# A change to a kernel

A Trainium2 kernel in Tile. Each change is traced through the code before it is run; then its result is given, and at the end why.

## The inputs

From the reference program:

~~~python
D_MODEL = 1024
BATCH = 1
SEQ = 2048
DEPTH = 1
GRID_W = 64
CTX_LEN = 256
MIX_WIDTH = D_MODEL
RG_WIDTH = MIX_WIDTH // 2
RG_BLOCKS = 8
RG_BLOCK = RG_WIDTH // RG_BLOCKS
RG_C = 8.0
CONV_W = 4
CONV_PAD_L = (CONV_W - 1) // 2
CONV_PAD_R = CONV_W - 1 - CONV_PAD_L
HG_WIDTH = MIX_WIDTH - RG_WIDTH
HG_HEAD = 128
HG_HEADS = HG_WIDTH // HG_HEAD
HG_CHUNK = 64
IN_SIZES = (RG_WIDTH, RG_WIDTH, HG_WIDTH, HG_WIDTH, HG_WIDTH, HG_WIDTH, HG_WIDTH)
N_IN = sum(IN_SIZES)
N_GROUPS = 4
EXPERTS_PER_GROUP = 8
N_EXPERTS = N_GROUPS * EXPERTS_PER_GROUP
TOP_K = 2
D_EXPERT = D_MODEL // 2
MOE_BLOCK = 256
ALPHA = (2.0 * DEPTH) ** 0.25
BETA = (8.0 * DEPTH) ** -0.25
LN_EPS = 1e-6
kernel_name = "hymba_rglru_hgrn2_hmoe_deepnorm_prefix"
~~~

The reference program's inputs, by name, type and shape:

~~~text
x: float32 [1, 2048, 1024]
c: float32 [1, 1024]
ctx: float32 [1, 256, 1024]
c_ctx: float32 [1024]
ada_w: float32 [1, 1024, 6144]
ada_b: float32 [1, 6144]
w_in: float32 [1, 1024, 3584]
rg_conv_w: float32 [1, 4, 512]
rg_conv_b: float32 [1, 512]
rg_gate_w: float32 [1, 2, 2, 8, 64, 64]
rg_gate_b: float32 [1, 2, 2, 512]
rg_lambda: float32 [1, 2, 512]
hg_lb_logits: float32 [2, 2, 512]
hg_norm_g: float32 [1, 512]
w_out: float32 [1, 1024, 1024]
ln1_g: float32 [1, 1024]
ln1_b: float32 [1, 1024]
router_g_w: float32 [1, 1024, 4]
router_g_b: float32 [1, 4]
router_e_w: float32 [1, 1024, 32]
router_e_b: float32 [1, 32]
exp_w1: float32 [1, 32, 1024, 512]
exp_w3: float32 [1, 32, 1024, 512]
exp_w2: float32 [1, 32, 512, 1024]
ln2_g: float32 [1, 1024]
ln2_b: float32 [1, 1024]
~~~

## The kernel

This version passes the check below. Parts that the changes do not touch are left out, as marked.

~~~python
from contextlib import ExitStack
import concourse.bass as bass
import concourse.tile as tile
from concourse import mybir
from concourse._compat import with_exitstack
from concourse.masks import make_identity
F32 = mybir.dt.float32
F32R = mybir.dt.float32r
I32 = mybir.dt.int32
U8 = mybir.dt.uint8
U32 = mybir.dt.uint32
AF = mybir.ActivationFunctionType
ALU = mybir.AluOpType
AX = mybir.AxisListType
PSUM = bass.MemoryType.PSUM
DRAM = bass.MemoryType.DRAM
D = 1024
L = 2048
LC = 256
W = 768
PASSES = ((256, 0), (0, 512), (0, 1280))
SPILL = 1280
KC = 8
NTILE = L // 128
ALPHA = 2.0 ** 0.25
EPS = 1e-6
FAR = -3.0e38
ASTAT = (1, 3, 5, 7, 9, 11, 13)
DADD = (3, 7, 11, 15)
LAG = 1
ROWS = [288] + [224] * 4 + [176] * 3 + [160] * 2 + [144] * 4 + [128] * 6 + [112] * 2 + [96] + [80] * 9
NOV = 30
PAST = 136
# ... lines 34 to 40 stand in the diff
    300fale 000lfae 500aelf 600leaf 100lfae 400alfe 200fale 101lefa 200alfe 220ealf 311ealf 311fale 310flae
    510aelf 610lefa 111lfae 500alfe 111fale 411lefa 210alfe 210ealf 311ealf 311fale 310flae 510aefl 610lefa
    111lfae 500alfe 211fale 412lefa 200alfe 210ealf 311ealf 311fale 310flae 510aelf 610lefa 102lfae 500lfae
    211fale 411lefa 210alfe 210ealf 311ealf 610eafl 211elaf 101lfea 301lfae 501elfa 420aefl 000efal 101lfea
    520lfea 510leaf 311elfa 501flae 300flae 601afel 610eafl 211elaf 101ealf 301lfae 501elfa 210aelf 300flea
    501lfea 520lfea 510leaf 311elaf 501flae 300flae 601elaf 610eafl 211elaf 601ealf 301lfae 501elaf 210aefl
    300feal 101lfea 520lfea 510afel 311elaf 601flae 300flae 601afel 610eafl 211elaf 101ealf 302lfae 501elfa
    200aefl 401efal 100lfea 520lfea 510leaf 311elaf 501flae 300flae 201afel 111fale 301ealf 100leaf 211alef
    501efla 200afle 401ealf 211afel 120afle 201efal 211aefl 010alfe 111fale 301ealf 111leaf 410alef 511fela
    200afle 411ealf 220lfae 220afle 601efal 211aefl 010alfe 111fale 300ealf 111leaf 211alef 511fela 200afle
    411ealf 211lfea 220afle 601efal 202aefl 010alfe 111fale 301ealf 110leaf 211fael 511fela 200alfe 411ealf
    120lfae 220afle 601efal 211aefl 010alfe 311fale 301flae 501afel 311flae 301eafl 304efal 300feal 310aelf
""".split()
RGX, RGG, HQ, HFF, HFB, HI, HG = (512 * i for i in range(7))
def cut(ap, off, dims):
    return bass.AP(tensor=ap.tensor, offset=ap.offset + off, ap=[list(ap.ap[0])] + [[s, n] for s, n in dims])
def rev(ap):
    (s, n) = ap.ap[-1]
    return bass.AP(tensor=ap.tensor, offset=ap.offset + s * (n - 1), ap=[list(ap.ap[0]), [-s, n]])
@with_exitstack
def hymba_kernel(ctx, tc, xT, ctxT, x, small, rows, ada_w, w_in, gate_w, w_out, router_w, w1, w3, w2, out):
    nc = tc.nc
    dve, act, pe, pool, sp = nc.vector, nc.scalar, nc.tensor, nc.gpsimd, nc.sync
    dram = ctx.enter_context(tc.tile_pool(name="dram", bufs=1, space=DRAM))
    modD = dram.tile([1, 4096], F32, name="modD")
    woD = dram.tile([D, D], F32, name="woD")
    oD = dram.tile([L, 512], F32, name="oD")
    hgD = dram.tile([512, L], F32, name="hgD")
    rgD = dram.tile([512, L], F32, name="rgD")
    qbD = dram.tile([4, 128, SPILL], F32, name="qbD")
    ubD = dram.tile([4, 128, SPILL], F32, name="ubD")
    sbD = dram.tile([4, 128, SPILL], F32, name="sbD")
    rsD = dram.tile([4, 2, 128, 4, W], F32, name="rsD")
    u2D = dram.tile([L + PAST, D], F32, name="u2D")
    accD = dram.tile([L + PAST, D], F32, name="accD")
    idxD = dram.tile([32 * LE, 2], I32, name="idxD")
    otD = dram.tile([1, 2 * (NOV + 2)], I32, name="otD")
    const = ctx.enter_context(tc.tile_pool(name="const", bufs=1))
    early = ctx.enter_context(ExitStack())
    big = ctx.enter_context(ExitStack())
    upool = early.enter_context(tc.tile_pool(name="upool", bufs=1))
    fk = early.enter_context(tc.tile_pool(name="fk", bufs=1))
    tmp = big.enter_context(tc.tile_pool(name="tmp", bufs=2))
    ca = big.enter_context(tc.tile_pool(name="ca", bufs=1))
    heads = ctx.enter_context(ExitStack())
    hgp = heads.enter_context(tc.tile_pool(name="hgp", bufs=1, side="right"))
    ident = const.tile([128, 128], F32, name="ident")
    make_identity(nc, ident)
    sm = ca.tile([128, 108], F32, name="sm")
    sp.dma_start(sm, small)
    cT = sm[:, 0:16].rearrange("p (k v) -> p k v", v=2)
    adab = sm[:, 16:32]
    convw = sm[:, 32:48].rearrange("p (t w) -> p t w", w=4)
    convb = sm[:, 48:52]
    gateb = sm[:, 52:68].rearrange("p (d g t) -> p d g t", d=2, g=2)
    lam = sm[:, 68:76].rearrange("p (d t) -> p d t", d=2)
    lbl = sm[:, 76:92].rearrange("p (l d h) -> p l d h", l=2, d=2)
    normg = sm[:, 92:96]
    psT = ctx.enter_context(tc.tile_pool(name="psT", bufs=2, space=PSUM))
    psP = early.enter_context(tc.tile_pool(name="psP", bufs=3, space=PSUM))
    psA = early.enter_context(tc.tile_pool(name="psA", bufs=2, space=PSUM))
    psO = early.enter_context(tc.tile_pool(name="psO", bufs=1, space=PSUM))
    start = ctx.enter_context(ExitStack())
    start.enter_context(tc.manual_schedule())
    lbc = ca.tile([128, 2, 4], F32, name="lbc")
    omlb = ca.tile([128, 2, 4], F32, name="omlb")
    rate = ca.tile([128, 2, 4], F32, name="rate")
    nrate = ca.tile([128, 2, 4], F32, name="nrate")
    sil = ca.tile([128, KC, 2], F32, name="sil")
# ... lines 110 to 197 left out
    def unit_fetch(c0):
        raw = upool.tile([128, KC, 128], F32, name="wr", tag="wr", bufs=NWR)
        sp.dma_start(raw, w_in[c0 // 128])
        return raw
    def unit_split(raw):
        hi = upool.tile([128, KC, 128], F32R, name="wh", tag="wh", bufs=2)
        lo = upool.tile([128, KC, 128], F32R, name="wl", tag="wl", bufs=2)
        split(hi, lo, raw)
        return hi, lo
    def split(hi, lo, raw, eng=dve):
        act.copy(hi, raw)
        eng.tensor_sub(lo, raw, hi.bitcast(F32))
    BLOCKS = [[(0, 256), (256, 512)], [(0, 384), (384, 384)], [(0, 384), (384, 384)]]
# ... lines 211 to 214 left out
    def fetch_u(p, bi, k, n, pl, tag, bufs):
        q0, x0 = PASSES[p]
        b0, bn = BLOCKS[p][bi]
        src = xT[:, x0 + b0 - q0:x0 + b0 - q0 + bn] if b0 >= q0 else ctxT[:, b0:b0 + bn]
        t = pl.tile([128, n, bn], F32, name="ur", tag=tag, bufs=bufs)
# ... lines 220 to 229 left out
    def mod_sum(n0, also=()):
        pr = psP.tile([128, 512], F32, name="pr", tag="pp")[:2, :]
        for k in range(0, KC, 2):
            aw = mod_fetch(n0, k)
            for kk in range(2):
                pe.matmul(pr, sil[:, k + kk, :], aw[:, kk, :], start=k + kk == 0, stop=k + kk == KC - 1)
# ... lines 236 to 276 left out
    def build_u(p, bi, raws):
        q0, x0 = PASSES[p]
        b0, bn = BLOCKS[p][bi]
        v = 0 if b0 >= q0 else 1
        def fetch(m):
            while len(raws) < min(m, KC):
# ... lines 283 to 285 left out
        uh = upool.tile([128, KC, bn], F32R, name="uh", tag=f"uh{bi}")
        ul = upool.tile([128, KC, bn], F32R, name="ul", tag=f"ul{bi}")
        u[p, bi] = uh, ul
        for k in range(KC):
            pool.tensor_scalar(raws[k], raws[k], sc1[k // 4][:, k % 4, v:v + 1], sh1[k // 4][:, k % 4, v:v + 1], op0=ALU.mult, op1=ALU.add)
            split(uh[:, k, :], ul[:, k, :], raws[k])
            fetch(k + 1 + NUR)
            yield
    def proj(w, u, n, between, mid=3):
        (wh, wl), (uh, ul) = w, u
        ps = psP.tile([128, 512], F32, name="pp", tag="pp")[:, :n]
        for k in range(KC):
            pe.matmul(ps, wh[:, k, :], uh[:, k, :], start=k == 0, stop=False)
            pe.matmul(ps, wh[:, k, :], ul[:, k, :], start=False, stop=False)
            pe.matmul(ps, wl[:, k, :], uh[:, k, :], start=False, stop=k == KC - 1)
# ... lines 301 to 303 left out
    def gated(nh):
# ... lines 305 to 307 left out
        for k in range(KC):
            raw = tmp.tile([128, 512], F32, name="wog", tag="mraw", bufs=1)
            sp.dma_start(raw, w_out[128 * k:128 * k + 128, s])
            yield
            pool.tensor_mul(raw, raw, g)
            pool.dma_start(woD[128 * k:128 * k + 128, s], raw)
            yield
    def mods():
        for g in range(8):
            acc = tmp.tile([128, 512], F32, name="macc", tag="macc", bufs=1)
            for k in range(KC):
                raw = tmp.tile([128, 512], F32, name="mraw", tag="mraw", bufs=1)
                sp.dma_start(raw, ada_w[128 * k:128 * k + 128, 2048 + 512 * g:2560 + 512 * g])
                yield
                if k == 0:
                    pool.tensor_scalar(acc, raw, sil[:, k, 0:1], None, op0=ALU.mult)
                else:
                    pool.tensor_scalar(raw, raw, sil[:, k, 0:1], None, op0=ALU.mult)
                    pool.tensor_add(acc, acc, raw)
                yield
            r = fk.tile([1, 512], F32, name="mr", tag="ev", bufs=3)
            sp.dma_start(r, rows[0:1, 512 * g:512 * g + 512])
            yield
            ps = psT.tile([128, 512], F32, name="pmr", tag="pt")
            pe.matmul(ps[0:1, :], ones[:, 0:1], acc, start=True, stop=True)
            dve.tensor_add(r, ps[0:1, :], r)
            sp.dma_start(modD[:, 512 * g:512 * g + 512], r)
            if g < 2:
                yield from gated(g)
    S = ca.tile([128, 4, 2, 128], F32, name="S")
    pool.memset(S, 0.0)
    fbs = ca.tile([128, 4, SPILL // 128], F32, name="fbs")
    class Head:
        def __init__(self, h, p):
            self.h, self.p = h, p
            self.F = fk.tile([128, 2, W], F32, name="F", tag="F", bufs=2)
            self.K = fk.tile([128, 2, W], F32, name="K", tag="K", bufs=2)
        def forget(self, d):
            F, K, h, dd = self.F, self.K, self.h, 1 - d
            def evac(ps, b0, bn):
                act.activation(F[:, d, b0:b0 + bn], ps, AF.Sigmoid)
                act.activation(K[:, d, b0:b0 + bn], ps, AF.Sigmoid, scale=-1.0)
                s = slice(b0, b0 + bn)
                dve.tensor_scalar(F[:, d, s], F[:, d, s], omlb[:, dd, h:h + 1], lbc[:, dd, h:h + 1], op0=ALU.mult, op1=ALU.add)
                dve.tensor_scalar(K[:, d, s], K[:, d, s], omlb[:, dd, h:h + 1], None, op0=ALU.mult)
            return evac
        def query(self, ps, b0, bn):
            if b0 == XBLOCKS[self.p][0][0]:
                self.q = hgp.tile([128, W], F32, name="q", tag="q")
            q = self.q[:, b0:b0 + bn]
            act.activation(q, ps, AF.Sigmoid)
            dve.tensor_mul(q, q, ps)
        def value(self, ps, b0, bn):
            if b0 == 0:
                self.vT = hgp.tile([128, W], F32, name="vT", tag="vT")
            act.copy(self.vT[:, b0:b0 + bn], ps)
        def turn_value(self):
            self.v = hgp.tile([128, NCH, 128], F32, name="v", tag="v", bufs=2)
            for c0 in (0, 3):
                pt = psT.tile([128, 4, 128], F32, name="pt", tag="pt")
                for c in range(3):
                    pe.transpose(pt[:, c, :], self.vT[:, 128 * (c0 + c):128 * (c0 + c) + 128], ident)
                act.copy(self.v[:, c0:c0 + 3, :], pt[:, :3, :])
        def gate(self, ps, b0, bn):
            q0, x0 = PASSES[self.p]
            g = fk.tile([128, 512], F32, name="hgt", tag="ev", bufs=3)[:, :bn]
# ... lines 374 to 380 stand in the diff
            c_x = q0 // 128
            nx = n - c_x
            groups = GROUPS[p]
            A = hgp.tile([128, n, 128], F32, name="A", tag="A")
            q = self.q
            k0 = hgp.tile([128, T], F32, name="k0", tag="km", bufs=3)
            dve.tensor_add(k0[:, q0:], K[:, 0, q0:], K[:, 1, q0:])
            Q = hgp.tile([128, 2, T], F32, name="Q", tag="Q")
            dve.tensor_tensor(Q[:, :, q0:], q[:, None, q0:].to_broadcast([128, 2, T - q0]), F[:, :, q0:], op=ALU.mult)
            yield
            for c0, m in groups:
                pa = psA.tile([128, 4, 128], F32, name="pa", tag="pa")
                for c in range(m):
                    s = slice(128 * (c0 + c), 128 * (c0 + c) + 128)
                    pe.matmul(pa[:, c, :], k0[:, s], q[:, s], start=True, stop=True)
                dve.tensor_tensor(A[:, c0:c0 + m, :], pa[:, :m, :], ident[:, None, :].to_broadcast([128, m, 128]), op=ALU.mult)
            for lv in range(7):
                b = 1 << lv
                nb = T // b
                xb = q0 // b
                km = hgp.tile([128, T], F32, name="km", tag="km", bufs=3)
                act.copy(cut(km, q0, [(2 * b, (nb - xb) // 2), (1, b)]), cut(K, T + q0, [(2 * b, (nb - xb) // 2), (1, b)]))
                act.copy(cut(km, q0 + b, [(2 * b, (nb - xb) // 2), (1, b)]), cut(K, q0 + b, [(2 * b, (nb - xb) // 2), (1, b)]))
                ka = cut(K, b, [(T - b, 2), (2 * b, nb // 2), (1, b)])
                dve.tensor_tensor(ka, ka, cut(F, 0, [(nb + 1, 2), (2, nb // 2), (0, b)]), op=ALU.mult)
                F2 = hgp.tile([128, 2, nb // 2], F32, name="F2", tag="F2" if lv % 2 == 0 else "F4")
                dve.tensor_tensor(F2, cut(F, 0, [(nb, 2), (2, nb // 2)]), cut(F, 1, [(nb, 2), (2, nb // 2)]), op=ALU.mult)
                yield
                for c0, m in groups:
                    pa = psA.tile([128, 4, 128], F32, name="pa", tag="pa")
                    for c in range(m):
                        s = 128 * (c0 + c)
                        pe.matmul(pa[:, c, :], km[:, s:s + 128], cut(Q, s, [(2 * b, 64 // b), (T + b, 2), (1, b)]), start=True, stop=True)
                    dve.copy_predicated(A[:, c0:c0 + m, :], masks[:, None, lv, :].to_broadcast([128, m, 128]), pa[:, :m, :])
                qa = cut(Q, q0, [(T + b, 2), (2 * b, (nb - xb) // 2), (1, b)])
                dve.tensor_tensor(qa, qa, cut(F, xb + 1, [(nb - 1, 2), (2, (nb - xb) // 2), (0, b)]), op=ALU.mult)
                F = F2
                if lv == 1:
                    self.turn_value()
            v = self.v
            if p < 2:
                sp.dma_start(qbD[h][:, x0:x0 + 128 * nx], Q[:, 0, q0:])
                dve.tensor_copy(fbs[:, h, x0 // 128:x0 // 128 + nx], F[:, 0, c_x:])
            Uf = hgp.tile([128, n, 128], F32, name="Uf", tag="km", bufs=3)
            Ub = hgp.tile([128, n, 128], F32, name="Ub", tag="km", bufs=3)
            for c0 in range(0, n, 2):
                pt = psT.tile([128, 2, 2, 128], F32, name="ptk", tag="pt")
                for d in range(2):
                    for c in range(2):
                        pe.transpose(pt[:, d, c, :], K[:, d, 128 * (c0 + c):128 * (c0 + c) + 128], ident)
                kT = fk.tile([128, 2, 2, 128], F32, name="kT", tag="ev", bufs=3)
                act.copy(kT, pt)
                yield
                pu = psT.tile([128, 2, 2, 128], F32, name="pu", tag="pt")
                for d in range(2):
                    for c in range(2):
                        pe.matmul(pu[:, d, c, :], kT[:, d, c, :], v[:, c0 + c, :], start=True, stop=True)
                act.copy(Ub[:, c0:c0 + 2, :], pu[:, 0])
                act.copy(Uf[:, c0:c0 + 2, :], pu[:, 1])
            S0 = [tmp.tile([128, 128], F32, name="S0", tag=f"S0{d}", bufs=1) for d in range(2)]
            keep = [hgp.tile([128, n, 128], F32, name="keep", tag=f"keep{d}") for d in range(2)]
            def chain(d, U, order):
                dve.tensor_copy(S0[d], S[:, h, d, :])
                st, cur = {}, S0[d]
                for c in order:
                    st[c] = cur
# ... lines 447 to 465 left out
            for c0, m in groups:
# ... lines 467 to 476 left out
                t0 = x0 + 128 * c0 - q0
                act.dma_start(oD[t0:t0 + 128 * m, 128 * h:128 * h + 128].rearrange("(c p) v -> p c v", p=128), o[:, :m, :])
# ... lines 479 to 494 left out
    class Lru:
        def __init__(self, t, p):
            self.t, self.p = t, p
        def conv(self, ps, b0, bn):
            t = self.t
            if b0 == 0:
# ... lines 501 to 504 left out
            xc = self.xc[:, b0:b0 + bn]
            row = 64 if b0 >= PASSES[self.p][0] else bn
# ... lines 507 to 515 left out
        def gates(self, b0, bn):
            t = self.t
            s = slice(b0, b0 + bn)
            for d in range(2):
                for g, dst in ((0, self.a(d)[:, s]), (1, self.u(d)[:, s])):
                    pg = psP.tile([128, 512], F32, name="pg", tag="pp")[:, :bn]
# ... lines 522 to 551 left out
        def gelu_in(self, ps, b0, bn):
            act.copy(self.st[:, 3, b0:b0 + bn], ps)
# ... lines 554 to 556 left out
        def back(self, a, u, hg=None, t0=None):
# ... lines 558 to 562 left out
            if hg is not None:
                dve.tensor_add(hb, hb, hg[0])
                dve.tensor_mul(hb, hb, hg[1])
                pool.dma_start(rgD[128 * t:128 * t + 128, t0:t0 + n], hb)
# ... lines 567 to 579 left out
            yield
            self.back(all4[:, 0, :n0], all4[:, 1, :n0], (all4[:, 2, :n0], all4[:, 3, :n0]), PASSES[0][1])
    slots = []
    def add(p, c0, blocks, evac, then=None):
        for i, (b0, bn) in enumerate(blocks):
            slots.append((p, c0, 0 if b0 == 0 else 1, b0, bn, evac, then if i == len(blocks) - 1 else None))
    scans, todo = [], []
    def plan(i, p):
        hd, lr = [], []
        c = 128 * i
        def head():
            if not hd:
                hd.append(Head(i, p))
            return hd[0]
        def lru():
            if not lr:
                lr.append(Lru(i, p))
            return lr[0]
        def start_scan():
            scans.append(head())
        def conv(ps, b0, bn):
            lru().conv(ps, b0, bn)
            todo.append(lambda: lru().gates(b0, bn))
        def middle():
            todo.append(lambda: lru().steps())
        def finish():
            todo.append(lambda: lru().gelu())
            todo.append(lambda: lru().close())
        def hgrn():
            add(p, HFF + c, BLOCKS[p], lambda ps, b0, bn: head().forget(1)(ps, b0, bn))
            add(p, HFB + c, BLOCKS[p], lambda ps, b0, bn: head().forget(0)(ps, b0, bn))
            add(p, HQ + c, XBLOCKS[p], lambda ps, b0, bn: head().query(ps, b0, bn))
            add(p, HI + c, BLOCKS[p], lambda ps, b0, bn: head().value(ps, b0, bn), start_scan)
        def rglru():
            add(p, RGX + c, BLOCKS[p], conv, middle)
            add(p, RGG + c, XBLOCKS[p], lambda ps, b0, bn: lru().gelu_in(ps, b0, bn), finish)
        def outgate():
            add(p, HG + c, XBLOCKS[p], lambda ps, b0, bn: head().gate(ps, b0, bn))
        return hgrn, rglru, outgate
    for p in range(3):
        parts = [plan(i, p) for i in range(4)]
        for hgrn, rglru, outgate in parts:
            hgrn()
            rglru()
            if p < 2:
                outgate()
        if p == 2:
            for part in parts:
                part[2]()
    for si in range(len(slots), 3, -1):
        a, b, c, d = slots[si - 4:si]
        turn = si == len(slots) or slots[si][0] != d[0] or (si - 4 > 0 and slots[si - 5][0] != a[0])
        if turn and [x[2] for x in (a, b, c, d)] == [0, 1, 0, 1]:
            slots[si - 4:si] = [a, c, b, d]
    units = []
    for sl in slots:
        if sl[:2] not in units:
            units.append(sl[:2])
    uses = [units.index(sl[:2]) for sl in slots]
    last_use = {n: si for si, n in enumerate(uses)}
    last_block = {}
    for si, sl in enumerate(slots):
        last_block[sl[0], sl[2]] = si
    wo = []
    def wo_places(parts):
        for n, tag in parts:
            hi, lo = (upool.tile([128, n, D], F32R, name="wo" + x, tag=tag % x, bufs=2 if n == 1 else 1) for x in "hl")
            for k in range(n):
                wo.append((hi[:, k, :], lo[:, k, :]))
    wraw = []
    def wo_fetch(m):
        while len(wraw) < min(m, KC):
            j = len(wraw)
            if j in (4, 5):
                wraw.append(upool.tile([128, D], F32, name="wr", tag="wr", bufs=2))
            else:
# ... lines 656 to 668 stand in the diff
        fill = []
        state = dict(scan=None)
        def split_to(m):
            while len(ws) < min(m, len(units)):
                ws.append(unit_split(raws[len(ws)]))
                fetch_to(len(ws) + NWR)
        def fetch_to(m):
            while len(raws) < min(m, len(units)):
                raws.append(unit_fetch(units[len(raws)][1]))
        def later():
            if todo:
                f = todo.pop(0)
                if callable(f):
                    f = f()
                if f is not None and next(f, 0) != 0:
                    todo.insert(0, f)
        def step():
            if state["scan"] is None and scans:
                state["scan"] = scans.pop(0).run()
            if state["scan"] is not None and next(state["scan"], 0) == 0:
                state["scan"] = None
        def filler(n=1):
            for _ in range(n):
                if fill and next(fill[0], 0) == 0:
                    fill.pop(0)
        done = []
        fetch_to(1 + NWR)
        for _ in build_u(0, 0, u00):
            pass
        for _ in build_u(0, 1, u01):
            pass
        mod, tables = mods(), init_tables()
        for si, (p, c0, bi, b0, bn, evac, then) in enumerate(slots):
            if si == 3:
                level_masks()
            n = uses[si]
            while fill and (p, bi) in [x for x, g in done if g in fill]:
                filler()
            split_to(n + 1)
            mid, now, after = (int(v) for v in TURNS[si][:3])
            def advance(m):
                for _ in range(m):
                    step()
            ps = proj(ws[n], u[p, bi], bn, lambda: advance(now), mid)
            fresh = []
            if p < 2:
                if last_block[p, 0] - 2 == si:
                    ahead = build_u(p + 1, 0, [])
                    next(ahead)
                if last_block[p, bi] == si:
# ... lines 719 to 725 stand in the diff
                if ch == 'e':
                    evac(ps, b0, bn)
                elif ch == 'f':
                    filler()
                elif ch == 'a':
                    advance(after)
                else:
                    later()
            filler(3)
            if then is not None:
                then()
            if p == 2 and last_block[p, bi] == si:
                wo_places([((3, "u%s0"), (1, "w%s")), ((4, "u%s1"),)][bi])
                if bi == 0:
                    fresh.append(wo_split())
            elif si < 5:
                next(tables, 0)
            elif not fill:
                next(mod, 0)
                if si % MODS[p] == 0:
                    next(mod, 0)
            filler()
            fill += fresh
            if si - len(slots) in EXTRA:
                later()
        for _ in mod:
            pass
        while state["scan"] is not None or scans or todo or fill:
            step()
            later()
            filler()
    project()
    start.close()
    heads.close()
    def rows_to(pl, name, lo, n=D, src=None):
        t = pl.tile([128, n], F32, name=name)
        act.dma_start(t, (rows if src is None else src)[0:1, lo:lo + n].to_broadcast([128, n]))
        return t
    def rstd_of(pl, var, n, scale, eng=dve):
        r = pl.tile([128, n], F32, name="rstd")
        eng.tensor_scalar(r, var, scale, EPS, op0=ALU.mult, op1=ALU.add)
        pool.tensor_tensor(r, r, nhalf[:, :n], op=ALU.pow)
        return r
    with ExitStack() as st:
        fl = st.enter_context(tc.tile_pool(name="fl", bufs=3, side="right"))
        big.close()
        fc = st.enter_context(tc.tile_pool(name="fc", bufs=1))
        fp = st.enter_context(tc.tile_pool(name="fp", bufs=2))
        fs = st.enter_context(tc.tile_pool(name="fs", bufs=2))
        st.enter_context(tc.manual_schedule())
        fk4 = [fk.tile([128, 2 * W], F32, name=n, tag=t, bufs=2) for n, t in (("sq", "F"), ("l1g", "K"), ("l1b", "F"), ("l2g", "K"))]
        l1g, l1b, l2g = (t[:, :D] for t in fk4[1:])
        l2b = fc.tile([128, D], F32, name="l2b")
        sc2 = fp.tile([128, D], F32, name="fu")
        rw = fk4[3][:, D:D + 40 * KC].rearrange("p (k e) -> p k e", e=40)
        rb = fc.tile([128, 40], F32, name="rb")
        def constants():
            pool.memset(rb[:, 4:8], FAR)
            pool.memset(rw[:, :, 4:8], 0.0)
            for t, src, lo in ((l1g, rows, 4096), (l1b, rows, 4096 + D), (l2g, modD, 2 * D), (l2b, modD, D), (rb[:, 0:4], rows, 4096 + 4 * D), (rb[:, 8:40], rows, 4100 + 4 * D)):
                n = t.shape[-1]
                sp.dma_start(t, src[0:1, lo:lo + n].to_broadcast([128, n]))
            rk = router_w.rearrange("(k p) e -> p k e", p=128)
            sp.dma_start(rw[:, :, 0:4], rk[:, :, 0:4])
            sp.dma_start(rw[:, :, 8:40], rk[:, :, 4:36])
        M, Y, U, E = {}, {}, {}, {}
        scattered = []
        spacer = fc.tile([1, 1], F32, name="spacer")
        def loads(i):
# ... lines 795 to 804 left out
            sp.dma_start(d["hg"], hgD[:, r0:r0 + 128].rearrange("(h p) t -> p h t", p=128))
            d["m"] = fl.tile([128, KC, 128], F32, name="fm", bufs=3)
            sp.dma_start(d["m"][:, 0:4, :], rgD[:, r0:r0 + 128].rearrange("(h p) t -> p h t", p=128))
            d["x"] = fp.tile([128, D], F32, name="fx", bufs=4)
# ... lines 809 to 820 left out
        def head_stat(i):
# ... lines 822 to 824 left out
            sq = fk4[0][:, D:D + 128]
# ... lines 826 to 832 left out
        def mixed(i):
# ... lines 834 to 838 left out
            mh = fp.tile([128, KC, 128], F32R, name="mh")
            ml = fp.tile([128, KC, 128], F32R, name="ml")
            act.copy(mh, d["m"])
            d["s"] = mh, ml
        def mixed_low(i):
# ... lines 844 to 846 left out
            d["r"] = fp.tile([128, D], F32, name="fr")
            d["bs"] = fs.tile([128, 2, 6], F32, name="bs")
        def outproj(i, nh, between):
# ... lines 850 to 852 left out
            ps = psP.tile([128, 512], F32, name="py", tag="pp")
            for k in range(KC):
                pe.matmul(ps, mh[:, k, :], wo[k][0][:, s], start=k == 0, stop=False)
                pe.matmul(ps, ml[:, k, :], wo[k][0][:, s], start=False, stop=False)
                pe.matmul(ps, mh[:, k, :], wo[k][1][:, s], start=False, stop=k == KC - 1)
# ... lines 858 to 873 left out
        def affine(i):
            r = M.pop(i)["r"]
            u2 = U[i] = fp.tile([128, D], F32, name="fu")
# ... lines 877 to 886 left out
        def turn_u(i):
            u2 = U.pop(i)
            uT = fp.tile([128, KC, 128], F32, name="uT", bufs=1)
# ... lines 890 to 895 left out
        def logits(i, k):
            if k == 0:
                E[i] = psA.tile([128, 40], F32, name="pl", tag="pa")
            pe.matmul(E[i], U[i][:, k, :], rw[:, k, :], start=k == 0, stop=k == KC - 1)
# ... lines 900 to 941 left out
            yield
            dve.reciprocal(wt[:, 0:1], c[:, 5:6])
            yield
            dve.tensor_scalar(wt[:, 1:2], wt[:, 0:1], c[:, 4:5], None, op0=ALU.mult)
        def count(i):
            ee, ho, both = E.pop(i)
            pc = psA.tile([128, 2, 32], F32, name="pc", tag="pa")
            pe.matmul(pc[:, 0, :], tri, both, start=True, stop=True)
            pe.matmul(pc[:, 1, :], ones, both, start=True, stop=True)
            E[i] = ee, ho, pc
        def place(i):
            ee, ho, pc = E.pop(i)
            pos = fs.tile([128, 32], F32, name="pos")
            dve.tensor_add(pos, pc[:, 0, :], base)
            dve.tensor_add(base, base, pc[:, 1, :])
            dve.tensor_tensor(ho, ho, pos[:, None, :].to_broadcast([128, 2, 32]), op=ALU.mult)
            sl = fs.tile([128, 2], F32, name="sl")
            dve.tensor_reduce(sl, ho, axis=AX.X, op=ALU.add)
            dve.scalar_tensor_tensor(dest[:, i, :], ee, float(LE), sl, op0=ALU.mult, op1=ALU.add)
            for k in range(2):
                pool.memset(spacer, 0.0)
                sc = pool.indirect_dma_start(out=idxD, out_offset=bass.IndirectOffsetOnAxis(ap=dest[:, i, k:k + 1], axis=0),
                                        in_=tok[:, i, k, :], in_offset=None)
                for other in scattered:
                    tc.declare_no_dep(sc.ins, other.ins, reason="every slot is one token's")
                scattered.append(sc)
        lead = fs.tile([128, 32], F32, name="lead", bufs=1)
        def choose():
            most = fs.tile([128, 8], F32, name="gm")
            which = fs.tile([128, 8], U32, name="gi")
            c = fs.tile([128, 8], F32, name="c")
            dve.max(most, base)
            dve.max_index(which, most, base)
            dve.tensor_copy(lead_e, which[0:1, 0:1])
            dve.tensor_copy(c[:, 0:1], which[:, 0:1])
            dve.tensor_scalar(lead, iota, c[:, 0:1], None, op0=ALU.is_equal)
            dve.scalar_tensor_tensor(base, lead, 128.0, base, op0=ALU.mult, op1=ALU.max)
            e = nc.values_load(lead_e[0:1, 0:1], engines=(mybir.EngineType.SP,), min_val=0, max_val=31)
            sp.dma_start(lead_ix, idxD[bass.ds(e * LE, 128), :])
            X = upool.tile([128, D], F32, name="X0", tag="wr", bufs=2)
            pool.indirect_dma_start(out=X, out_offset=None, in_=u2D, in_offset=bass.IndirectOffsetOnAxis(ap=lead_ix[:, 0:1], axis=0))
            return e, X
        def turn_lead(X):
            pts = []
            for k0 in (0, 4):
                pt = psT.tile([128, 4, 128], F32, name="ptx", tag="pt")
                for k in range(4):
                    pe.transpose(pt[:, k, :], X[:, 128 * (k0 + k):128 * (k0 + k) + 128], ident)
                pts.append(pt)
            return pts
        def ranks():
            key, cmp, oh = (fs.tile([32, 32], F32, name=n, bufs=1) for n in ("key", "cmp", "oh"))
            kcol = fs.tile([32, 1], F32, name="kcol", bufs=1)
            dve.scalar_tensor_tensor(key, base[:32], 32.0, iota[:32], op0=ALU.mult, op1=ALU.subtract)
            dve.scalar_tensor_tensor(key, lead[:32], float(1 << 20), key, op0=ALU.mult, op1=ALU.add)
            dve.tensor_mul(cmp, key, ident[:32, :32])
            dve.tensor_reduce(kcol, cmp, axis=AX.X, op=ALU.add)
            dve.tensor_scalar(cmp, key, kcol, None, op0=ALU.is_gt)
            dve.tensor_reduce(rank, cmp, axis=AX.X, op=ALU.add)
            dve.tensor_scalar(oh, iota[:32], rank, None, op0=ALU.is_equal)
            pt = psA.tile([128, 64], F32, name="ptt", tag="pa")
            pe.matmul(pt[0:1, :32], ecol, oh, start=True, stop=True)
            dve.tensor_copy(etab[0:1], pt[0:1, :32])
        order = [12, 11, 10, 15, 14, 13] + list(range(9, -1, -1))
        LEAD = NTILE - 3
        at = lambda j, f: f(order[j]) if 0 <= j < NTILE else None
# ... lines 1008 to 1013 stand in the diff
            def between0(k):
                if k == 2:
                    at(j - 2, turn_u)
            def between1(k):
                if k == 1:
                    at(j - 3, count)
                at(j - 2, lambda i: logits(i, k))
            at(j - 1, lambda i: post(i, 1))
            at(j - 1, stats1)
            for _ in range(3):
                next(top, 0)
            if on:
                outproj(order[j], 0, between0)
            else:
                between0(2)
            if j == 0:
                dve.tensor_scalar(sc2, l2g, 1.0, None, op0=ALU.add)
                dve.tensor_mul(l2g, sc2, l1g)
                dve.tensor_mul(sc2, sc2, l1b)
                dve.tensor_add(l2b, l2b, sc2)
                pool.tensor_scalar(l1g, l1g, ALPHA, None, op0=ALU.mult)
                pool.tensor_scalar(l1b, l1b, ALPHA, None, op0=ALU.mult)
            at(j - 1, norm1)
            for x_ in top:
                if x_:
                    break
            at(j - 1, affine)
            for _ in top:
                pass
            if on:
                post(order[j], 0)
            at(j + 2, head_norm)
# ... lines 1046 to 1051 stand in the diff
            else:
                for k in range(KC):
                    between1(k)
            at(j - 3, place)
            if j - 3 == LEAD:
                lead_reg, lead_x = choose()
            at(j + 2, head_scale)
            at(j - 1, stores)
        lead_pt = turn_lead(lead_x)
        ranks()
    early.close()
    tb = ctx.enter_context(tc.tile_pool(name="tb", bufs=1))
    otab = tb.tile([1, 2, NOV + 2], I32, name="otab")
    tabs = tb.tile([32, 6, 32], F32, name="tabs")
    tcol = tb.tile([32, 8], F32, name="tcol")
    start2 = ctx.enter_context(ExitStack())
    start2.enter_context(tc.manual_schedule())
    oh, col, cge, le, eq, j128 = (tabs[:, n, :] for n in range(6))
    ccol, erank, cnt, ov, oend, n1, n2 = (tcol[:, n:n + 1] for n in range(7))
    def overflow():
        dve.tensor_scalar(j128, iota[:32], 128.0, None, op0=ALU.mult)
        dve.tensor_scalar(oh, iota[:32], rank, None, op0=ALU.is_equal)
        dve.tensor_mul(col, base[:32], ident[:32, :32])
        dve.tensor_reduce(ccol, col, axis=AX.X, op=ALU.add)
        yield
        pt = psT.tile([128, 512], F32, name="ptt", tag="pt")
        pe.matmul(pt[:32, 0:1], oh, ecol, start=True, stop=True)
        pe.matmul(pt[:32, 1:2], oh, ccol, start=True, stop=True)
        dve.tensor_copy(erank, pt[:32, 0:1])
        dve.tensor_scalar(cnt, pt[:32, 1:2], nfix, None, op0=ALU.subtract)
        dve.tensor_scalar(cge[:, :16], j128[:, :16], cnt, None, op0=ALU.is_lt)
        dve.tensor_reduce(ov, cge[:, :16], axis=AX.X, op=ALU.add)
        yield
        pt = psT.tile([128, 512], F32, name="ptt", tag="pt")
        pe.matmul(pt[:32, 0:1], tri[:32, :32], ov, start=True, stop=False)
        pe.matmul(pt[:32, 0:1], ident[:32, :32], ov, start=False, stop=True)
        dve.tensor_copy(oend, pt[:32, 0:1])
        dve.tensor_scalar(le, iota[:32], oend, None, op0=ALU.is_ge)
        yield
        pt = psT.tile([128, 512], F32, name="ptt", tag="pt")
        pe.matmul(pt[:32, :32], ones[:32, :32], le, start=True, stop=True)
        dve.tensor_scalar(eq, pt[:32, :32], ecol, None, op0=ALU.is_equal)
        dve.scalar_tensor_tensor(n1, erank, float(LE), nfix, op0=ALU.mult, op1=ALU.add)
        dve.tensor_scalar(n2, ov, -128.0, None, op0=ALU.mult)
        yield
        pt = psT.tile([128, 512], F32, name="ptt", tag="pt")
        pe.matmul(pt[0:1, 0:32], erank, eq, start=True, stop=True)
        pe.matmul(pt[0:1, 32:64], n1, eq, start=True, stop=False)
        pe.matmul(pt[0:1, 32:64], n2, le, start=False, stop=True)
        pe.matmul(pt[0:1, 64:65], ones[:32, 0:1], ov, start=True, stop=True)
        pool.memset(otab, 0)
        dve.tensor_copy(otab[0:1, 0, :NOV], pt[0:1, :NOV])
        dve.tensor_add(otab[0:1, 1, :NOV], pt[0:1, 32:32 + NOV], j128[0:1, :NOV])
        dve.tensor_copy(otab[0:1, 0, NOV:NOV + 1], pt[0:1, 64:65])
        sp.dma_start(otD, otab[0:1].rearrange("p a n -> p (a n)"))
    gc = ctx.enter_context(tc.tile_pool(name="gc", bufs=1))
    l2b = gc.tile([128, D], F32, name="l2b")
    with ExitStack() as st:
        psH = st.enter_context(tc.tile_pool(name="psH", bufs=2, space=PSUM))
        psY = st.enter_context(tc.tile_pool(name="psY", bufs=2, space=PSUM))
        er = st.enter_context(tc.tile_pool(name="er", bufs=NRAW))
        eu = st.enter_context(tc.tile_pool(name="eu", bufs=NUP))
        ed = st.enter_context(tc.tile_pool(name="ed", bufs=NDOWN))
        ex = st.enter_context(tc.tile_pool(name="ex", bufs=2))
        eg = st.enter_context(tc.tile_pool(name="eg", bufs=1))
        g2 = rows_to(eg, "g2", 3 * D, src=modD)
# ... lines 1118 to 1125 left out
        def split(raw, n):
            pl = eu if n < 8 else ed
            hi = pl.tile([128, 1024], F32R, name="whi", tag="whi")
            lo = pl.tile([128, 1024], F32R, name="wlo", tag="wlo")
            act.copy(hi, raw)
            dve.tensor_sub(lo, raw, hi.bitcast(F32))
            k = 4 if n < 8 else 2
            return [t.rearrange("p (k c) -> p k c", k=k) for t in (hi, lo)]
# ... lines 1134 to 1137 left out
        def gather(ix, n):
            X = ex.tile([128, D], F32, name="X", tag="X", bufs=3)
# ... lines 1140 to 1156 left out
        def put(py, ix, n):
            y = ex.tile([128, D], F32, name="y", tag="y")
# ... lines 1159 to 1164 left out
        class Block:
# ... lines 1166 to 1168 left out
            def slots(self):
# ... lines 1170 to 1172 left out
            def places(self):
                x = ex.tile([128, KC, 2, 128], F32R, name="xx", tag=self.slot, bufs=1)
# ... lines 1175 to 1186 left out
            def up(self, s):
# ... lines 1188 to 1190 left out
                for kk in range(4):
                    k = 4 * (s % 2) + kk
                    for g in range(2):
# ... lines 1194 to 1197 left out
                        pe.matmul(p, self.xh[:, k, :], wl[:, kk, :], start=False, stop=k == KC - 1, skip_group_check=True)
# ... lines 1199 to 1215 left out
        class Wide:
# ... lines 1217 to 1220 left out
            def slots(self):
# ... lines 1222 to 1224 left out
            def turn(self, i):
                n, m = self.n, self.m
                if i == 0:
                    self.x = ex.tile([128, KC, 2, n], F32R, name="xw", tag=self.slot, bufs=1)
# ... lines 1229 to 1231 left out
            def up(self, s, kk):
# ... lines 1233 to 1236 left out
                for fb in range(2):
                    f = slice(128 * fb, 128 * fb + 128)
                    for g in range(2):
# ... lines 1240 to 1242 left out
                        pe.matmul(p[:, :n], wl[:, kk, f], self.x[:, k, 0, :], start=False, stop=k == KC - 1)
# ... lines 1244 to 1267 left out
        while many or one:
            if many:
                sched.append(many.pop(0))
            if one:
                sched.append(one.pop())
# ... lines 1273 to 1275 left out
        for s_, r in enumerate(sched):
            o = 0 if s_ else 128
            if o:
                blocks.append((s_, 0, o, False))
            blocks.append((s_, o, ROWS[r] - o, True))
# ... lines 1281 to 1292 left out
        state = dict(fetch=0, split=0, up=0, down=0)
# ... lines 1294 to 1298 left out
        def pump(m):
            while m and state["split"] < len(pieces):
                s_, n = pieces[state["split"]]
                if (n < 8 and 8 * s_ + n - NUP >= state["up"]) or (n >= 8 and 4 * s_ + n - 8 - NDOWN >= state["down"]):
                    return
                weights[s_][n] = split(raws.pop((s_, n)), n)
                state["split"] += 1
                fetch_to(state["split"] + NRAW)
                m -= 1
        if True:
# ... lines 1309 to 1314 left out
            def place(t):
                if len(B) <= t < nb:
                    s_, o, n, _ = blocks[t]
                    slot = "xw" if wide[t] or (not wide[t - 1] and B[t - 1].slot == "xs") else "xs"
                    B.append((Wide if wide[t] else Block)(reg(s_) * LE + o, n, weights[s_], slot))
                    B[t].slots()
# ... lines 1321 to 1335 left out
            def late(t):
                if t == nb // 2:
                    sp.dma_start(l2b, rows[0:1, 4096 + 3 * D:4096 + 4 * D].to_broadcast([128, D]))
            fetch_to(2)
            B.append(Block(reg(0) * LE, 128, weights[0], "xs"))
# ... lines 1341 to 1347 left out
            for t in range(nb):
                for s_ in range(4):
# ... lines 1350 to 1367 left out
                    elif s_ >= 2:
                        turn(t + 1, s_ - 2)
                    pump(2)
                    if s_ == 0:
                        if t:
                            prepare(t + 2)
                        late(t)
# ... lines 1375 to 1387 left out
        with tc.For_i(0, nov) as i:
# ... lines 1389 to 1394 left out
            b.slots()
# ... lines 1396 to 1398 left out
            for n in range(12):
                b.w[n] = split(fetch(e, n), n)
# ... lines 1401 to 1407 left out
    with ExitStack() as st:
# ... lines 1409 to 1412 left out
        l2row = gs.tile([1, D], F32, name="l2row", bufs=1)
        sp.dma_start(l2row, rows[0:1, 4096 + 2 * D:4096 + 3 * D])
        f = [gp.tile([128, D], F32, name="f") for _ in range(NTILE)]
        for i in range(NTILE):
            sp.dma_start(f[i], accD[128 * i:128 * i + 128, :])
        l2g = psG.tile([128, D], F32, name="l2g")
# ... lines 1419 to 1421 left out
        def stats2(i):
            mv[i] = gs.tile([128, 2], F32, name="mv2")
            if i in ASTAT:
                sq = gp.tile([128, D], F32, name="sq2", bufs=1)
                act.activation(sq, f[i], AF.Identity, scale=-1.0 / D, accum_out=mv[i][:, 0:1])
# ... lines 1427 to 1432 left out
        def scale2(i):
            rs[i] = rstd_of(gs, mv[i][:, 1:2], 1, 1.0 / D if i in ASTAT else 1.0)
# ... lines 1435 to 1450 left out
def lay(i):
# ... lines 1452 to 1456 left out
    cc = np.stack([i["c"][0], i["c_ctx"]], -1).reshape(KC, 128, 2).transpose(1, 0, 2).reshape(128, 16)
# ... lines 1458 to 1465 left out
    w_in = i["w_in"][0].reshape(KC, 128, 28, 128).transpose(2, 1, 0, 3)
# ... lines 1467 to 1472 left out
def kernel(**inputs):
# ... lines 1474 to 1479 left out
    for name in _INS:
        a = np.ascontiguousarray(laid[name])
        arrays[f"in_{name}_dram"] = a
        args.append(nc.dram_tensor(f"in_{name}_dram", a.shape, mybir.dt.from_np(a.dtype), kind="ExternalInput").ap())
    args.append(nc.dram_tensor("out_0_dram", (L, D), F32, kind="ExternalOutput").ap())
# ... lines 1485 to 1487 left out
    return r.results[0]["out_0_dram"].reshape(1, L, D)
~~~

## The check

Each version is built for the chip and then run in the instruction-level simulator with its race detector on. The run must end, and the outputs must be finite and agree with the reference within bounds. A version can fail by a data race, a semaphore race, a deadlock, NaN or inf, wrong values, a read of memory that it has not written, or a refusal by the build. The simulator fills memory that was never written with NaN and refuses most reads of bytes that still belong to an earlier tile. Tile gives a tile its slot at its first write; tiles of one tag take their slots in the order in which the code first writes them, while other ready work may be reordered; a deadlock over slots is found when the kernel is built.

## Change 1, to the kernel above

~~~diff
--- before.py
+++ after.py
@@ -34,7 +34,7 @@
 LE = L + 128
 NRAW, NUP, NDOWN = 8, 9, 4
 NWR, NUR = 2, 4
-SPOOL = ()
+WO_LATE = 3
 EXTRA = (-9, -8, -2, -1)
 MODS = (4, 8, 4)
 TURNS = """
@@ -374,7 +374,7 @@
             act.activation(g, ps, AF.Sigmoid)
             dve.scalar_tensor_tensor(g, g, normg[:, self.h:self.h + 1], ps, op0=ALU.mult, op1=ALU.mult)
             t0 = x0 + b0 - q0
-            sp.dma_start(hgD[128 * self.h:128 * self.h + 128, t0:t0 + bn], g)
+            (pool if self.p == 2 and self.h == 3 and b0 else sp).dma_start(hgD[128 * self.h:128 * self.h + 128, t0:t0 + bn], g)
         def run(self):
             h, p, F, K, T, n = self.h, self.p, self.F, self.K, W, NCH
             q0, x0 = PASSES[p]
@@ -656,13 +656,13 @@
                 wraw.append(fk.tile([128, D], F32, name="wor", tag="FK"[j % 2], bufs=2))
             sp.dma_start(wraw[j], woD[128 * j:128 * j + 128, :])
     def wo_split():
-        for j in range(KC):
+        for j in range(KC - WO_LATE):
             while j >= len(wo):
                 yield
             wo_fetch(j + 1)
-            split(*wo[j], wraw[j], pool if j in SPOOL else dve)
+            split(*wo[j], wraw[j])
             if j >= 1:
-                wo_fetch(j + 5)
+                wo_fetch(min(j + 5, KC - WO_LATE))
             yield
     def project():
         raws, ws = [raw0], [w0]
@@ -719,7 +719,7 @@
                     fresh.append(build_u(p + 1, 1, []) if bi else ahead)
                     done.append(((p + 1, bi), fresh[0]))
             elif si >= len(slots) - 6:
-                wo_fetch(2 if si < len(slots) - 2 else 4 if len(ws) < len(units) else 8)
+                wo_fetch(2 if si < len(slots) - 2 else 4 if len(ws) < len(units) else KC - WO_LATE)
             if n + 1 >= len(ws) and (n == 0 or last_use[n - 1] <= si):
                 split_to(n + 2)
             for ch in TURNS[si][3:]:
@@ -1008,6 +1008,8 @@
         for j in range(-3, NTILE + 4):
             on = 0 <= j < NTILE
             at(j + 3, loads)
+            if j == -3:
+                wo_fetch(KC)
             if j == -2:
                 constants()
             top = iter(()) if not 0 <= j - 3 < NTILE else top2(order[j - 3])
@@ -1046,6 +1048,9 @@
             at(j + 1, mixed)
             at(j + 2, head_sum)
             at(j + 1, mixed_low)
+            if j == -1:
+                for k in range(KC - WO_LATE, KC):
+                    split(*wo[k], wraw[k])
             at(j + 2, head_stat)
             if on:
                 outproj(order[j], 1, between1)
~~~

### Trace

1. The diff, hunk by hunk.
 - Constants: `SPOOL` goes and `WO_LATE = 3` arrives, so KC - WO_LATE = 5.
 - `gate`: for p == 2, h == 3 and b0 nonzero, the store of `g` (fk tag "ev", 3 slots) to `hgD` moves from the sp queue to the pool queue.
 - `wo_split`: the loop covers j = 0..4 instead of 0..7. The split always uses dve, and fetching is capped at 5.
 - `project`: the final `wo_fetch` limit goes from 8 to 5.
 - Main loop at j == -3: `wo_fetch(KC)` after `loads`. It touches `wraw[5]` (upool "wr"), `wraw[6]` (fk "F") and `wraw[7]` (fk "K").
 - Main loop at j == -1: three `split(*wo[k], wraw[k])` for k = 5, 6, 7, after `mixed_low` and before `head_stat`.

2. Removed name. `SPOOL` was printed only in the old split call, where it was an empty tuple. The old expression therefore always chose dve, and `split(*wo[j], wraw[j])` defaults to dve. Nothing changes there.

3. The `gate` store. `g` is SBUF fp32 and `hgD` is DRAM fp32 with equal shapes, so there is no cast, and gpsimd may issue a plain DMA. The slot in "ev" is released after the DMA's completion. Readers of `hgD` are the `sp.dma_start(d["hg"], hgD[...])` loads, some of which now depend on a pool-queue DMA. The Trainium skill's DMA page says that different queues give no order and that the completion semaphore does. Tile tracks a DRAM pool tile such as `hgD` and generates that wait. This hunk closes.

4. `wo_split` by hand. At j = 0, `wo_fetch(1)`, then split. At j = 1, `wo_fetch(2)`, split, `wo_fetch(min(6, 5))`. At j = 4, `wo_fetch(5)`, split, `wo_fetch(5)`. `len(wraw)` ends at 5 and the generator ends.
 - The call near the end of `project` passes at most 5, so no raw tile 5..7 appears in `project`.
 - `wo_places` appends 3 + 1 + 4 = 8 pairs, so `wo[5..7]` exist by name before the late split. They are the last three k of the "uh1"/"ul1"-tagged tile, whose slot was taken when k = 4 was written.

5. Do the late splits come before their readers? `outproj(order[0], 0, ...)` first runs at j = 0 and reads `wo[k]` for k = 0..7. The splits are at j = -1. The data order is right, and act.copy and dve.tensor_sub on fp32 SBUF are legal as before.

6. Is `split` in this scope the right function? The expert phase defines `def split(raw, n)` in the same enclosing function `hymba_kernel`, printed later. The loop body is executed directly in `hymba_kernel`, before that later `def` rebinds the name, so the three-argument form is still bound. The call supplies hi, lo and raw, which matches.

7. Slots of `wraw[5]`. Tag "wr" has 2 slots; `wraw[4]` holds one and the weight raws are finished. `X0`, also "wr", is first written in `choose()` at j - 3 == 13, long after the split at j = -1. Closed.

8. Tags "F" and "K", 2 slots each. In `wo_fetch` j in (4, 5) goes to "wr" and the rest to `"FK"[j % 2]`. So "F" receives raws 0, 2, 6 and "K" receives raws 1, 3, 7.
 - Afterwards `fk4` makes four tiles: sq on "F", l1g on "K", l1b on "F", l2g on "K". Creation gives no slot; the first write does.
 - In the old code raws 6 and 7 were fetched and split inside `project`, so both slots of each tag were free or freeing before any `fk4` tile was written.

9. First writes in the new order, tag "K". At j = -3, `wraw[7]` takes one slot. At j = -2 `constants()` runs `pool.memset(rw[:, :, 4:8], 0.0)`, and `rw` is a view of `fk4[3]`, so l2g takes the second slot. Then `sp.dma_start(t, ...)` for l1g needs a third. It must wait for `wraw[7]` to be released, after `dve.tensor_sub` of the k = 7 split at j = -1.
 - Does that alone close a cycle? The sp queue stalls at l1g. Work on act and dve up to the late split needs loads of `order[0]` (j = -3) and `order[1]` (j = -2, issued before `constants`). Loads for `order[2]`, at j = -1, are first needed by head work at j = 0, after the split. On this tag alone sp merely waits.

10. First writes, tag "F". At j = -3, `wraw[6]` takes one slot (raw 0 and raw 2 have been split and are free). At j = -2 `constants()` writes l1b by `sp.dma_start`, taking the second slot; l1b lives on for the normalisation and is written again at j == 0 by `pool.tensor_scalar(l1b, ...)`. Next in the tag is sq.
 - `head_stat` contains `sq = fk4[0][:, D:D + 128]`, and `at(j + 2, head_stat)` calls it for `order[0]` already at j = -2.
 - So sq needs a slot at j = -2 while "F" holds `wraw[6]` and l1b.

11. What frees one of them? l1b stays. `wraw[6]` is released only after its last reader, `split(*wo[6], wraw[6])`, which the code writes at j = -1, a whole trip after `head_stat(order[0])`. The block runs under `st.enter_context(tc.manual_schedule())`, which by its name keeps each engine's written order.
 - The lines of `head_stat` that name the engine writing sq are left out. If it is act, act stops at sq and never reaches `act.copy(hi, raw)` for k = 6. If it is dve, it never reaches `tensor_sub` for k = 6.
 - If it is pool, pool stops there. `head_scale` for `order[0]` follows at j = -2, and `mixed(order[0])` at j = -1 issues `act.copy(mh, d["m"])` before the splits. That copy most likely needs the scaled head result, hence the statistic, so act would still stall ahead of the split.

12. Could sq have been written before `wraw[6]`? The only earlier call is `loads(order[0])` at j = -3, whose printed lines fill `d["hg"]`, `d["m"]` and `d["x"]`, not `fk4[0]`. Part of `loads` is left out, but nothing printed gives it the sq tile. The l1g wait in step 9 makes things worse: l1g sits ahead of l1b on sp, and both precede sq in the code.

13. Correction to step 9: l1g's wait is harmless only if the j = -1 split is reached. With step 10 it is not, so l1g and everything behind it on sp stall too.

14. Weighing. The removed name, moved store, bounds and late data order hold. The fault is three tiles of tag "F" (`wraw[6]`, l1b, sq) over two slots: the third's first write stands a trip before the read that releases the first. Tile respects slots, so this would be no overwrite or wrong value but a cycle of waits that the builder would find. The remaining doubt lies in the unprinted engine and body of `head_stat`, and in how strictly manual scheduling fixes the order. The forecast is a slot deadlock at build.

Verdict before the run: it deadlocks (chance of passing: 7 in 100).

### Result

The version deadlocked.

~~~text
DeadlockException: Deadlock detected!
Tile l1g_9228 (needed by I-9260, InstDMACopy from kernel.py::787) is waiting for a slot of tag 'K' of pool 'fk' (bufs=2); all of that tag's slots are held by l2g_9230, wor_9248.
If the tiles on a line above must be live at the same time, raise bufs= for their tag or give some of them another tag.
  line 1490, in kernel: with tile.TileContext(nc) as tc:
~~~

## Trying a fix

Steps 9, 10 and 13 found it: l1g_9228 waits on 'K' behind l2g_9230 and wor_9248, which is `wraw[7]`; 'F' has the same slip through `wraw[6]`, l1b and sq. A repair must put the late splits ahead of `constants()` and `head_stat`, freeing both slots.

~~~diff
--- before.py
+++ after.py
@@ -1012,4 +1012,6 @@
                 wo_fetch(KC)
             if j == -2:
+                for k in range(KC - WO_LATE, KC):
+                    split(*wo[k], wraw[k])
                 constants()
             top = iter(()) if not 0 <= j - 3 < NTILE else top2(order[j - 3])
@@ -1049,7 +1051,4 @@
             at(j + 2, head_sum)
             at(j + 1, mixed_low)
-            if j == -1:
-                for k in range(KC - WO_LATE, KC):
-                    split(*wo[k], wraw[k])
             at(j + 2, head_stat)
             if on:
~~~

At j = -2 the splits wait only for raws fetched at j = -3 and for work of `project`. They release one slot each of 'F' and 'K' before `constants()` and `head_stat` ask for them, so l2g and l1g fit 'K', and l1b and sq fit 'F'. No tile or byte is added. The remaining risk is a wait in the left-out part of `loads`, or a second fault behind the deadlock, such as one from the moved `hgD` store. Both seem small. Chance of passing: 86 in 100.

The patched version passed the check.

The run confirms that splitting raws 5, 6 and 7 ahead of `constants()` removes the deadlock; the moved `hgD` store is in that version too and passed with it. The patch frees a slot of both 'F' and 'K', so its run does not tell which tag closed the cycle. The patched version was not run on a chip. The patch cures the fault for the check. It gives up one trip of the delay that the change wanted. "A repair must put" is too strong: the message also offers more `bufs=` or another tag.

## Why change 1 failed

`wraw[7]` keeps one slot of 'K' until the split at j = -1 and l2g holds the other, so the DMA of l1g in `constants()` at j = -2 waits for a split that the written order does not reach. The deciding rule comes mostly from the check and the message: first writes within a tag follow code order, from the check, and a tile needs a free slot of its tag, from the message. That a slot is kept until the last access to its tile is Tile's release rule, which neither of them spells out. Before the change, raws 6 and 7 were fetched and split inside `project`, before any fk4 tile was written.

On a chip. The build stops while the instructions are being ordered, so no program exists and nothing reaches a chip.

The trace in hindsight. The decision came from steps 9 to 11 and 13: late raws outlive the first writes of the fk4 tiles.

Step 9 is false in "On this tag alone sp merely waits": l1b is queued behind l1g on sp, and sq must follow l1b in tag "F", so the "K" wait likely closes the cycle without raw 6. Step 13 partly corrects it. Step 10 is false where it lets l1b take the second slot of "F": its DMA stands behind that of l1g on sp, so l1b is not written while l1g waits. Step 14 ranks "three tiles of tag "F"" as the fault, while the message reports "K".

Steps 10 to 12 rested on left-out lines of `head_stat` and `loads`; the message does not name sq, so that link is not confirmed. The result settles that written order was not relaxed enough to escape. The patched version keeps the tags and slot counts and moves only the late splits, which bears out that their place decided the case.

To carry over. When a fetch and its reader move past a phase boundary, list the new phase's tiles that share the fetched tile's tag. Count the fetched tile, and those of the others that are first written before the delayed reader and still live, against `bufs`, and follow what is queued behind the one that waits.
